# A change to a kernel

A Trainium2 kernel in raw Bass. Each change is traced through the code before it is run; then its result is given, and at the end why.

## The inputs

From the reference program:

~~~python
D_MODEL = 1024
BATCH = 1
SEQ = 1024
DEPTH = 2
D_PLE = 256
N_MIXERS = 2
GDN_HEADS = 8
GDN_DK = 128
GDN_DV = 128
GDN_CONV = 4
GDN_CHUNK = 64
GDN_QK = GDN_HEADS * GDN_DK
GDN_V = GDN_HEADS * GDN_DV
GDN_IN = 2 * GDN_QK + 2 * GDN_V + 2 * GDN_HEADS
FOX_HEADS = 16
FOX_DH = 64
FOX_BLOCK = 128
FOX_W = FOX_HEADS * FOX_DH
FOX_IN = 4 * FOX_W + FOX_HEADS
N_GDN = (DEPTH + 1) // 2
N_FOX = DEPTH // 2
DN_ALPHA = (2 * DEPTH) ** 0.25
DN_BETA = (8 * DEPTH) ** -0.25
LN_EPS = 1e-5
RMS_EPS = 1e-6
kernel_name = 'hybrid_gdn_fox_deepnorm_ple'
F32 = jnp.float32
_drawn_inputs = setup_inputs
def setup_inputs(seed: int = 0) -> dict:
    key = jax.random.key(seed)
    ks = jax.random.split(key, 20)
    nrm = jax.random.normal
    x = nrm(ks[0], (BATCH, SEQ, D_MODEL), F32)
    p = nrm(ks[1], (DEPTH, BATCH, SEQ, D_PLE), F32)
    ln_g = 1.0 + 0.02 * nrm(ks[2], (DEPTH, D_MODEL), F32)
    ln_b = 0.02 * nrm(ks[3], (DEPTH, D_MODEL), F32)
    ple_w_gate = nrm(ks[4], (DEPTH, D_MODEL, D_MODEL), F32) * D_MODEL ** -0.5
    ple_w_proj = nrm(ks[5], (DEPTH, D_PLE, D_MODEL), F32) * D_PLE ** -0.5
    gdn_w_in = nrm(ks[6], (N_GDN, D_MODEL, GDN_IN), F32) * D_MODEL ** -0.5
    gdn_conv_w = nrm(ks[7], (N_GDN, GDN_CONV, 2 * GDN_QK + GDN_V), F32) * GDN_CONV ** -0.5
    gdn_a_log = jnp.log(jax.random.uniform(ks[8], (N_GDN, GDN_HEADS), F32, 1.0, 16.0))
    dt = jnp.exp(jax.random.uniform(ks[9], (N_GDN, GDN_HEADS), F32, np.log(1e-3), np.log(1e-1)))
    gdn_dt_bias = dt + jnp.log(-jnp.expm1(-dt))
    gdn_norm_g = 1.0 + 0.02 * nrm(ks[10], (N_GDN, GDN_DV), F32)
    gdn_w_out = nrm(ks[11], (N_GDN, GDN_V, D_MODEL), F32) * (GDN_V ** -0.5) * DN_BETA
    fox_w_in = nrm(ks[12], (N_FOX, D_MODEL, FOX_IN), F32) * D_MODEL ** -0.5
    fox_b_f = jax.random.uniform(ks[13], (N_FOX, FOX_HEADS), F32, 1.0, 5.0)
    fox_q_norm_g = 1.0 + 0.02 * nrm(ks[14], (N_FOX, FOX_DH), F32)
    fox_k_norm_g = 1.0 + 0.02 * nrm(ks[15], (N_FOX, FOX_DH), F32)
    fox_w_out = nrm(ks[16], (N_FOX, FOX_W, D_MODEL), F32) * (FOX_W ** -0.5) * DN_BETA
    return {'x': x, 'p': p, 'ln_g': ln_g, 'ln_b': ln_b, 'ple_w_gate': ple_w_gate,
            'ple_w_proj': ple_w_proj, 'gdn_w_in': gdn_w_in, 'gdn_conv_w': gdn_conv_w,
            'gdn_a_log': gdn_a_log, 'gdn_dt_bias': gdn_dt_bias, 'gdn_norm_g': gdn_norm_g,
            'gdn_w_out': gdn_w_out, 'fox_w_in': fox_w_in, 'fox_b_f': fox_b_f,
            'fox_q_norm_g': fox_q_norm_g, 'fox_k_norm_g': fox_k_norm_g, 'fox_w_out': fox_w_out}
def setup_inputs(seed=0):
    import zlib
    import numpy as np
    out = dict(_drawn_inputs(seed))
    spreads = {}
    factors = {'gdn_norm_g': 8.0, 'fox_q_norm_g': 8.0, 'fox_k_norm_g': 8.0}
    for name, (base, spread) in spreads.items():
        noise = np.random.default_rng([zlib.crc32(name.encode()), seed]).standard_normal(out[name].shape)
        drawn = base * np.exp(spread * noise) if base else spread * noise
        out[name] = __import__('jax').numpy.asarray(drawn.astype(out[name].dtype))
    for name, factor in factors.items():
        out[name] = (out[name] * factor).astype(out[name].dtype)
    return out
~~~

## The kernel

This version passes the check below. Parts that the changes do not touch are left out, as marked.

~~~python
import numpy as np
from contextlib import ExitStack
import concourse.bass as bass
from concourse import mybir
F32 = mybir.dt.float32
F32R = mybir.dt.float32r
ALU = mybir.AluOpType
ACT = mybir.ActivationFunctionType
P = 128
D = 1024
T = 1024
KT = D // P
NT = T // P
HALF = 512
H = 8
DK = 128
TAPS = 4
BIG = 1e30
RMS_EPS = 1e-6
# ... lines 20 to 27 left out
    def sb(self, name, shape, dtype=F32):
        return self.enter_context(self.nc.sbuf_tensor(f"{self.name}_{name}", shape, dtype))
    def ps(self, name, shape):
        return self.enter_context(self.nc.psum_tensor(f"{self.name}_{name}", shape, F32))
    def sem(self, name):
        self.semaphores.append(self.nc.alloc_semaphore(f"{self.name}_{name}"))
        return self.semaphores[-1]
# ... lines 35 to 48 left out
    def __call__(self, instruction, signal=None, ends=True):
        if not ends:
            return
        sem = self.own if signal is None else signal
# ... lines 53 to 57 left out
        step(pool.affine_select(out=ap, in_=ap, compare_op=compare, fill=fill, base=base,
                                pattern=pattern, channel_multiplier=multiplier))
    step(pool.memset(c["ident"][:], 0.0))
    step(pool.affine_select(out=c["ident"][:], in_=c["ident"][:], compare_op=ALU.not_equal, fill=1.0, base=0,
                            pattern=[[-1, P]], channel_multiplier=1), ident_made)
# ... lines 63 to 71 left out
    step(pool.affine_select(out=view, in_=view, compare_op=ALU.not_equal, fill=-1.0, base=-1,
                            pattern=[[-2, P // 2]], channel_multiplier=1))
# ... lines 74 to 84 left out
def transpose_input(nc, x, c, xh, xl, after):
    with Phase(nc, "in") as ph:
        sb, ps, sem = ph.sb, ph.ps, ph.sem
# ... lines 88 to 125 left out
        def _(act):
            step = Step(act, act_step)
            for n in range(2 * NT):
                where, src = piece(n)
                act.wait_ge(x_turned, n + 1)
                step(act.activation(xh[where], src, ACT.Copy), high_made)
        @block.vector
        def _(dve):
            step = Step(dve, dve_step)
            for n in range(2 * NT):
                where, src = piece(n)
                dve.wait_ge(high_made, n + 1)
                step(dve.tensor_tensor(xl[where], src, xh[where].bitcast(F32), ALU.subtract), low_made)
def log_one_plus(dve, step, y, out, z2, series):
    step(dve.tensor_scalar(z2[:], y[:], 2.0, None, ALU.add))
    step(dve.reciprocal(out[:], z2[:]))
    step(dve.tensor_tensor(y[:], y[:], out[:], ALU.mult))
    step(dve.tensor_tensor(z2[:], y[:], y[:], ALU.mult))
    step(dve.tensor_scalar(series[:], z2[:], 2.0 / 17, None, ALU.mult))
    for odd in (15, 13, 11, 9, 7, 5, 3):
        step(dve.scalar_tensor_tensor(series[:], series[:], 2.0 / odd, z2[:], ALU.add, ALU.mult))
    step(dve.scalar_tensor_tensor(out[:], series[:], 2.0, y[:], ALU.add, ALU.mult))
# ... lines 148 to 153 left out
AT_FIRST = 8
AT_VALUES = 9
AT_LEVELS = 11
# ... lines 157 to 172 stand in the diff
AT_G_SUMS = 24
AT_G_ROWS = 28
def delta_net(nc, c, ring, ahead, after, xh, xl, gates, w_in, gate_bias, a_log_dram, conv_w, norm_g, g_rows_dram, qkvz_space, o_t):
    with Phase(nc, "gdn") as ph:
        sb, ps, sem = ph.sb, ph.ps, ph.sem
        w_raw = column_blocks(ring)
        w_hi = sb("w_hi", [P, 2, KT, P], F32R)
        w_lo = sb("w_lo", [P, 2, KT, P], F32R)
        raw = sb("raw", [P, 2, TAPS - 1 + T])
        qkvz = qkvz_space[:].rearrange("p (b n) t -> p b n t", b=2)
        g_rows = sb("g_bc", [P, T])
        lower = sb("lower", [P, T])
        inv = sb("inv", [P, T])
        inv_t = sb("inv_t", [P, T])
        att_t = sb("att_t", [P, T])
        y = sb("y", [P, 2, T // 4])
        k_rows = sb("k_rows", [P, T])
        v_rows = sb("v_rows", [P, T])
        eg = sb("eg", [P, T])
        squares = sb("squares", [P, T])
        rest = sb("rest", [P, P])
        v_new = sb("v_new", [P, P])
# ... lines 195 to 201 stand in the diff
        ab_hi, ab_lo = sb("ab_hi", [P, KT, 2 * H], F32R)[:], sb("ab_lo", [P, KT, 2 * H], F32R)[:]
        work = [by_head(o_t[:, 2, n * NT * H:(n + 1) * NT * H]) for n in range(6)]
        dt_bias, a_log = o_t[:, 3, 0:H], o_t[:, 3, H:2 * H]
        own_rows = o_t[0:NT * H, 4, 0:P]
        unit = [ps(f"unit{n}", [P, HALF]) for n in range(2)]
        w0, w1, w2 = ps("w0", [P, T]), ps("w1", [P, T]), ps("w2", [P, T])
        w_loaded = [sem(f"w_loaded{n}") for n in range(2)]
        g_loaded = sem("g_loaded")
        small = sem("taps_loaded")
        pool_step, act_step, dve_step = sem("gdn_pool_step"), sem("gdn_act_step"), sem("gdn_dve_step")
        w_high, w_low = sem("w_high"), sem("w_low")
# ... lines 213 to 218 stand in the diff
        k_turned, kd_made = sem("k_turned"), sem("kd_made")
        kk_made, qk_made, att_made = sem("kk_made"), sem("qk_made"), sem("att_made")
        q_decayed, inv2_made, inv2_turned, inv2_copied = sem("q_decayed"), sem("inv2_made"), sem("inv2_turned"), sem("inv2_copied")
# ... lines 222 to 225 left out
        gate_loaded, gate_high, gate_low = sem("gate_loaded"), sem("gate_high"), sem("gate_low")
        ab_product, ab_copied, ab_turned = sem("ab_product"), sem("ab_copied"), sem("ab_turned")
        exp_beta, exp_alpha, abs_made, g_made = sem("exp_beta"), sem("exp_alpha"), sem("abs_made"), sem("g_made")
# ... lines 229 to 234 stand in the diff
        def chunk(n):
            return slice(n * P, (n + 1) * P)
        @block.sync
        def _(sp):
# ... lines 239 to 243 left out
            sp.dma_start(ab_raw, w_in[:, 4 * H * DK:4 * H * DK + 2 * H].rearrange("(k p) n -> p k n", p=P)
# ... lines 245 to 271 left out
        def _(pool):
            step = Step(pool, pool_step)
            def low_part(j):
                pool.wait_ge(w_high, j + 1)
                step(pool.tensor_tensor(w_lo[:, j % 2], w_raw[:, j % 2], w_hi[:, j % 2].bitcast(F32),
                                        ALU.subtract), w_low)
            low_part(0)
            for it in range(H + 1):
                p = it - 1
# ... lines 281 to 291 stand in the diff
                        q = qkvz[:, p % 2, 0]
                        step(pool.tensor_tensor(q, q, eg[:], ALU.mult), q_decayed)
        @block.tensor
        def _(pe):
            def project(it, s):
                u, k = s // KT, s % KT
                n, j, half = 8 * it + u, 4 * it + u // 2, u % 2
                if k == 0:
                    pe.wait_ge(w_low, j + 1)
                    if n >= 2:
                        pe.wait_ge(unit_taken, n - 1)
                out, ts = unit[n % 2][:], slice(half * HALF, (half + 1) * HALF)
                pe.matmul(out, w_hi[:, j % 2, k, :], xh[:, k, ts], start=(k == 0), stop=False)
                pe.matmul(out, w_hi[:, j % 2, k, :], xl[:, k, ts], start=False, stop=False)
                mm = pe.matmul(out, w_lo[:, j % 2, k, :], xh[:, k, ts], start=False, stop=(k == KT - 1))
                if k == KT - 1:
                    mm.then_inc(unit_made, 1)
            def gate_work(s):
                if s == AT_GATES:
                    pe.wait_ge(gate_low, 1)
                    for half in range(2):
                        out, ts = w2[0:2 * H, half * HALF:(half + 1) * HALF], slice(half * HALF, (half + 1) * HALF)
                        for k in range(KT):
                            pe.matmul(out, ab_hi[:, k], xh[:, k, ts], start=(k == 0), stop=False)
                            pe.matmul(out, ab_hi[:, k], xl[:, k, ts], start=False, stop=False)
                            mm = pe.matmul(out, ab_lo[:, k], xh[:, k, ts], start=False, stop=(k == KT - 1))
                    mm.then_inc(ab_product, 1)
                if s == AT_GATES_TURNED:
                    pe.wait_ge(ab_copied, 1)
                    for n in range(NT):
                        mm = pe.transpose(w0[:, n * 2 * H:(n + 1) * 2 * H], ab_rows[:, chunk(n)],
                                          c["ident"][0:2 * H, 0:2 * H])
                    mm.then_inc(ab_turned, 1)
                if s == AT_G_SUMS:
                    pe.wait_ge(g_made, 1)
                    g = work[5].rearrange("p c h -> p (c h)")
                    pe.matmul(w1[:, 0:NT * H], c["tri"][:], g, start=True, stop=True)
                    pe.matmul(w1[:, HALF:HALF + NT * H], c["ones"][:], g, start=True, stop=True).then_inc(g_summed, 1)
# ... lines 330 to 333 left out
            def keep_warm(s):
                if s < AT_FIRST:
                    return
                if s == AT_FIRST:
                    pe.wait_ge(unit_taken, 8 * H)
                pe.matmul(unit[s % 2][:], w_hi[:, 0, 0, :], xh[:, 0, 0:HALF], start=True, stop=True)
            def column_sums(outs, src, signal):
                for half, out in enumerate(outs):
# ... lines 342 to 345 left out
                for n in chunks:
                    mm = pe.transpose(out[:, chunk(n)], src[:, chunk(n)], c["ident"][:])
                mm.then_inc(signal, 1)
# ... lines 349 to 355 stand in the diff
                        mm = pe.matmul(w2[:, chunk(n)], k[:, chunk(n)], k[:, chunk(n)], start=True, stop=True)
                    mm.then_inc(kk_made, 1)
                if s == AT_QK:
                    for n in range(NT):
                        mm = pe.matmul(w1[:, chunk(n)], k[:, chunk(n)], q[:, chunk(n)], start=True, stop=True)
# ... lines 361 to 365 left out
                if s == AT_KEYS:
                    if p:
                        pe.wait_ge(o_rms, p)
                    turn(w0, k, k_turned, range(NT))
                if s == AT_VALUES:
                    pe.wait_ge(v_ready, p + 1)
                    pe.wait_ge(att_made, p + 1)
# ... lines 373 to 380 stand in the diff
                    for g in range(2):
                        if what == 0:
                            if level == 0:
# ... lines 384 to 391 left out
                        if what == 1:
# ... lines 393 to 397 left out
                            for n in range(4):
                                mm = pe.matmul(w1[:, g * HALF + 64 * n:g * HALF + 64 * n + 64],
# ... lines 400 to 402 left out
                        if what == 2 and level < LEVELS - 1:
# ... lines 404 to 406 left out
                            turn(w0, inv_t, t_turned, range(4 * g, 4 * g + 4))
                n, what = (s - AT_CHUNKS) // 3, (s - AT_CHUNKS) % 3
                if 0 <= n < NT and s >= AT_CHUNKS:
                    if what == 0:
# ... lines 411 to 413 left out
                        pe.matmul(w0[:, chunk(n)], state[:, n % 2], q[:, chunk(n)], start=True, stop=False)
# ... lines 415 to 419 left out
                    if what == 2:
                        pe.wait_ge(vn_made, NT * p + n + 1)
                        pe.matmul(w1[:, 0:P], k_rows[:, chunk(n)], v_new[:], start=True, stop=True).then_inc(ds_made, 1)
                        pe.matmul(w0[:, chunk(n)], v_new[:], att_t[:, chunk(n)], start=False, stop=True
                                  ).then_inc(o_made, 1)
            for it in range(H + 1):
                for s in range(STEPS):
                    if it == 0:
                        gate_work(s)
                    if it < H:
                        project(it, s)
                    else:
# ... lines 432 to 443 stand in the diff
        def _(act):
            step = Step(act, act_step)
            def high_part(j):
# ... lines 447 to 452 left out
                step(act.activation(w_hi[:, j % 2], w_raw[:, j % 2], ACT.Copy), w_high)
            def take_unit(it, u):
                n, block_n, half = 8 * it + u, 3 * it + u // 2, u % 2
                act.wait_ge(unit_made, n + 1)
                if u >= 6:
                    if it >= 2:
                        act.wait_ge(o_done, it - 1)
                    step(act.activation(qkvz[:, it % 2, 3, half * HALF:(half + 1) * HALF], unit[n % 2][:], ACT.Copy),
                         unit_taken)
# ... lines 462 to 464 left out
                at = TAPS - 1 + half * HALF
                step(act.activation(raw[:, block_n % 2, at:at + HALF], unit[n % 2][:], ACT.Copy), unit_taken)
            def gate_work(s):
# ... lines 468 to 470 left out
                if s == AT_GATES_TURNED:
                    nc.scalar.preload_act_table_set("natural_log_exp_and_others")
                    act.wait_ge(ab_turned, 1)
                    turned = w0[:, 0:2 * NT * H].rearrange("p (c h) -> p c h", h=2 * H)
                    step(act.activation(work[0], turned[:, :, 0:H], ACT.Exp, scale=-1.0), exp_beta)
# ... lines 476 to 478 left out
                if s == AT_G_SUMS:
# ... lines 480 to 482 left out
                    step(act.activation(gates["last"][:], by_head(w1[:, HALF:HALF + NT * H]), ACT.Exp), g_exps)
# ... lines 484 to 486 left out
            def root(out, sums, signal, scale, bias):
                nc.scalar.preload_act_table_set("natural_log_exp_and_others")
                for half, part in enumerate(sums):
                    step(act.activation(out[:, half * HALF:(half + 1) * HALF], part, ACT.Ln, bias=bias,
                                        scale=scale))
                step(act.activation(out[:], out[:], ACT.Exp, scale=-0.5), signal)
            def own_work(h, s):
                q, k = qkvz[:, h % 2, 0], qkvz[:, h % 2, 1]
                if s == AT_SILU:
                    act.wait_ge(conv_made, 6 * h + 4)
# ... lines 497 to 511 stand in the diff
                    act.wait_ge(exponents, 2 * h + 2)
                    step(act.activation(att_t[:], att_t[:], ACT.Exp), decays)
                if s == AT_EG:
                    if h:
                        act.wait_ge(o_done, h)
                    step(act.activation(eg[:], g_rows[:], ACT.Exp), eg_made)
# ... lines 518 to 521 left out
            for it in range(H + 1):
                p = it - 1
                for s in range(STEPS):
# ... lines 525 to 529 left out
                        gate_work(s)
                    if it < H:
                        own_work(it, s)
                    if p < 0:
# ... lines 534 to 540 stand in the diff
                            step(act.activation(k_rows[:, chunk(n)], w0[:, chunk(n)], ACT.Copy,
                                                scale=gates["k_decay"][:, n, p:p + 1]),
                                 kd_made, n == NT - 1)
# ... lines 544 to 548 left out
                    if s == AT_VALUES:
                        act.wait_ge(v_turned, p + 1)
                        for n in range(NT):
                            step(act.activation(v_rows[:, chunk(n)], w1[:, chunk(n)], ACT.Copy,
                                                scale=gates["beta"][:, n, p:p + 1]),
                                 bv_made, n == NT - 1)
                    level, what = (s - AT_LEVELS) // 3, (s - AT_LEVELS) % 3
                    if 0 <= level < LEVELS - 1 and what == 2:
                        for g in range(2):
                            act.wait_ge(t_turned, 10 * p + 2 * level + g + 1)
                            step(act.activation(inv[:, g * HALF:(g + 1) * HALF], w0[:, g * HALF:(g + 1) * HALF],
                                                ACT.Copy), t_copied)
                    if s == AT_O_TAKE:
                        act.wait_ge(o_made, NT * p + NT // 2)
                        step(act.activation(o_t[:, p, 0:HALF], w0[:, 0:HALF], ACT.Copy), o_taken)
                    if s == AT_O_SQUARES:
                        act.wait_ge(o_made, NT * p + NT)
                        step(act.activation(o_t[:, p, HALF:T], w0[:, HALF:T], ACT.Copy), o_taken)
                        step(act.activation(eg[:], o_t[:, p], ACT.Square), o_squared)
                if it < H:
                    take_unit(it, 7)
                    v, z = qkvz[:, it % 2, 2], qkvz[:, it % 2, 3]
                    act.wait_ge(conv_made, 6 * it + 6)
                    step(act.activation(v, v, ACT.Silu), v_ready)
                    step(act.activation(z, z, ACT.Silu), z_ready)
        @block.vector
        def _(dve):
# ... lines 576 to 582 stand in the diff
            def gate_work(s):
                if s == AT_GATES_TURNED:
                    dve.wait_ge(exp_beta, 1)
                    step(dve.tensor_scalar(work[0], work[0], 1.0, None, ALU.add))
                    step(dve.reciprocal(gates["beta"][:], work[0]))
                    turned = w0[:, 0:2 * NT * H].rearrange("p (c h) -> p c h", h=2 * H)
                    step(dve.tensor_tensor(work[3], turned[:, :, H:2 * H],
                                           dt_bias.unsqueeze(1).to_broadcast([P, NT, H]), ALU.add))
                    step(dve.scalar_tensor_tensor(work[1], work[3], -1.0, work[3], ALU.mult, ALU.min), abs_made)
                    dve.wait_ge(exp_alpha, 1)
                    log_one_plus(dve, step, work[2], work[1], work[4], work[0])
                    step(dve.scalar_tensor_tensor(work[0], work[3], 0.0, work[1], ALU.max, ALU.add))
                    step(dve.scalar_tensor_tensor(work[5], work[0], -1.0,
                                                  a_log.unsqueeze(1).to_broadcast([P, NT, H]),
                                                  ALU.mult, ALU.mult), g_made)
                if s == AT_G_SUMS:
                    dve.wait_ge(g_summed, 1)
                    step(dve.tensor_copy(gates["g"][:], by_head(w1[:, 0:NT * H])), g_copied)
                    step(dve.tensor_tensor(work[0], by_head(w1[:, HALF:HALF + NT * H]), gates["g"][:], ALU.subtract),
                         g_copied)
                    dve.wait_ge(g_exps, 1)
                    step(dve.scalar_tensor_tensor(gates["neg_beta_eg"][:], gates["neg_beta_eg"][:], -1.0,
                                                  gates["beta"][:], ALU.mult, ALU.mult))
            def convolve(it, u, part):
                kind, half = u // 2, u % 2
                if part == 0:
                    dve.wait_ge(unit_taken, 8 * it + u + 1)
                src = raw[:, (3 * it + kind) % 2]
                out = qkvz[:, it % 2, kind, half * HALF:(half + 1) * HALF]
# ... lines 612 to 614 left out
                if part == 0:
                    step(dve.tensor_scalar(out, shifted, weight, None, ALU.mult))
                else:
                    step(dve.scalar_tensor_tensor(out, shifted, weight, out, ALU.mult, ALU.add),
# ... lines 619 to 632 left out
            def head_work(p, s):
                if s == AT_KK:
                    dve.wait_ge(kk_made, p + 1)
                    dve.wait_ge(decays, 2 * p + 1)
                    for g in range(2):
                        for n in range(4 * g, 4 * g + 4):
                            step(dve.scalar_tensor_tensor(lower[:, chunk(n)], w2[:, chunk(n)],
                                                          gates["beta"][:, n, p:p + 1], lower[:, chunk(n)],
                                                          ALU.mult, ALU.mult), None, n % 4 == 3)
                        four = slice(g * HALF, (g + 1) * HALF)
                        view = lambda ap: ap[:, four].rearrange("p (n t) -> p n t", n=4)
                        step(dve.tensor_tensor(view(inv), view(lower), c["odd_below"][:].unsqueeze(1).to_broadcast(
                            [P, 4, P]), ALU.mult))
                        step(dve.tensor_tensor(view(inv), view(inv), c["ident"][:].unsqueeze(1).to_broadcast(
                            [P, 4, P]), ALU.add), inv2_made)
                if s == AT_VALUES:
                    step(dve.memset(state[:, 0], 0.0), s_made)
                if s == AT_O_NORM:
                    dve.wait_ge(o_rms, p + 1)
                    dve.wait_ge(z_ready, p + 1)
                    step(dve.scalar_tensor_tensor(o_t[:, p], o_t[:, p], gain[:, 0:1], eg[:], ALU.mult, ALU.mult))
                    step(dve.tensor_tensor(o_t[:, p], o_t[:, p], qkvz[:, p % 2, 3], ALU.mult), o_done)
                if s == AT_QK:
                    dve.wait_ge(qk_made, p + 1)
                    dve.wait_ge(decays, 2 * p + 2)
                    step(dve.tensor_tensor(att_t[:, 0:HALF], w1[:, 0:HALF], att_t[:, 0:HALF], ALU.mult))
                    step(dve.tensor_tensor(att_t[:, HALF:T], w1[:, HALF:T], att_t[:, HALF:T], ALU.mult), att_made)
                level, what = (s - AT_LEVELS) // 3, (s - AT_LEVELS) % 3
                if 0 <= level < LEVELS:
                    for g in range(2):
                        four = slice(g * HALF, g * HALF + 256)
                        if what == 0:
                            dve.wait_ge(y_product, 12 * p + 2 * level + g + 1)
                            mask = c["level_mask"][:, level].unsqueeze(1).to_broadcast([P, 4, P // 2])
                            step(dve.tensor_tensor(y[:, g].rearrange("p (n t) -> p n t", n=4),
                                                   w2[:, four].rearrange("p (n t) -> p n t", n=4), mask, ALU.mult),
                                 y_made)
                        if what == 1:
                            dve.wait_ge(x_product, 12 * p + 2 * level + g + 1)
                            x = right_halves(inv_t[:, g * HALF:(g + 1) * HALF], level)
                            step(dve.tensor_tensor(x, x, as_blocks(w1[:, four], level), ALU.add), x_made)
                n, what = (s - AT_CHUNKS) // 3, (s - AT_CHUNKS) % 3
                if 0 <= n < NT and s >= AT_CHUNKS:
                    if what == 0:
                        dve.wait_ge(ks_made, NT * p + n + 1)
                        step(dve.scalar_tensor_tensor(rest[:], w2[:, 0:P], gates["neg_beta_eg"][:, n, p:p + 1],
                                                      v_rows[:, chunk(n)], ALU.mult, ALU.add), rest_made)
# ... lines 680 to 682 left out
                    if what == 2:
                        dve.wait_ge(ds_made, NT * p + n + 1)
                        step(dve.scalar_tensor_tensor(state[:, (n + 1) % 2], state[:, n % 2],
                                                      gates["last"][:, n, p:p + 1], w1[:, 0:P], ALU.mult, ALU.add),
# ... lines 687 to 698 left out
def mixer_out(nc, c, ring, ahead, after, o, turned, residual, w_out, ln_g, ln_b, w_hi, w_lo, x1, name):
    with Phase(nc, name) as ph:
        sb, ps, sem = ph.sb, ph.ps, ph.sem
# ... lines 702 to 708 left out
        rstd, eps = sb("rstd", [P, 2]), sb("eps", [P, 1])
# ... lines 710 to 861 left out
def gated_embedding(nc, c, ring, ahead, after, x1, p_emb, w_gate, w_proj, out_dram, xh, xl, stored, name):
    KP = p_emb.shape[1] // P
    with Phase(nc, name) as ph:
        sb, ps, sem = ph.sb, ph.ps, ph.sem
        RAW, KW = 2, KP + KT
        w_raw = ring
        w_hi, w_lo = sb("w_hi", [P, KW, D], F32R), sb("w_lo", [P, KW, D], F32R)
# ... lines 869 to 1049 left out
        def _(dve):
# ... lines 1051 to 1062 left out
            def add(t, half):
# ... lines 1064 to 1099 left out
FH = 16
DH = 64
PAIRS = FH // 2
# ... lines 1103 to 1105 left out
def fox_values(nc, c, ring, ahead, after, xh, xl, w_in, b_f, c_rows, values, gate_z):
    with Phase(nc, "fv") as ph:
        sb, ps, sem = ph.sb, ph.ps, ph.sem
        RAW, PANELS = 4, 4
        w_raw = value_blocks(ring)
        w_hi, w_lo = sb("w_hi", [P, 2, KT, HALF], F32R), sb("w_lo", [P, 2, KT, HALF], F32R)
# ... lines 1112 to 1146 left out
        def _(pe):
            def multiply(n, t, k):
# ... lines 1149 to 1151 left out
                pe.matmul(bank[t][:], xh[:, k, ts], w_hi[:, b, k], start=(k == 0), stop=False)
                pe.matmul(bank[t][:], xh[:, k, ts], w_lo[:, b, k], start=False, stop=False)
                mm = pe.matmul(bank[t][:], xl[:, k, ts], w_hi[:, b, k], start=False, stop=(k == KT - 1))
# ... lines 1155 to 1161 left out
            for n in range(1, PANELS):
                pe.wait_ge(w_low, (n + 1) * KT)
                for t in range(NT):
                    if n == 1 and t == 1:
                        pe.wait_ge(taken, NT)
                        pe.wait_ge(f_low, 1)
                        for k in range(KT):
                            for half in range(2):
                                out, ts = bank[NT - 2 + half][0:FH], slice(half * HALF, (half + 1) * HALF)
                                pe.matmul(out, f_hi[:, k], xh[:, k, ts], start=(k == 0), stop=False)
                                pe.matmul(out, f_hi[:, k], xl[:, k, ts], start=False, stop=False)
                                mm = pe.matmul(out, f_lo[:, k], xh[:, k, ts], start=False, stop=(k == KT - 1))
# ... lines 1174 to 1200 left out
        def _(act):
            step = Step(act, act_step)
            def high(m):
# ... lines 1204 to 1210 left out
                step(act.activation(w_hi[:, n % 2, k], w_raw[:, m % RAW], ACT.Copy), w_high)
# ... lines 1212 to 1238 left out
        def _(dve):
            step = Step(dve, dve_step)
            def low(m):
                n, k = m // KT, m % KT
                dve.wait_ge(w_high, m + 1)
                step(dve.tensor_tensor(w_lo[:, n % 2, k], w_raw[:, m % RAW], w_hi[:, n % 2, k].bitcast(F32),
# ... lines 1245 to 1251 left out
            step(dve.tensor_tensor(work[0][:], small_bank, bias[:].unsqueeze(1).to_broadcast([P, NT, FH]), ALU.add))
            step(dve.scalar_tensor_tensor(work[1][:], work[0][:], -1.0, work[0][:], ALU.mult, ALU.min), abs_made)
# ... lines 1254 to 1258 left out
            dve.wait_ge(c_summed, 1)
            step(dve.tensor_scalar(work[4][:], small_bank, -1.0, None, ALU.mult), c_ready)
            for m in range(3 * KT, PANELS * KT):
                low(m)
F_STEPS = 32
AT_SUMS = 1
AT_Q_SQUARES = 20
AT_ITEMS = 7
ITEMS = 2 * NT
LAG_TURN, LAG_OUT = 2, 3
def fox_attention(nc, c, ring, ahead, after, xh, xl, w_in, q_gain, k_gain, c_rows, values, gate_z):
    with Phase(nc, "fa") as ph:
        sb, ps, sem = ph.sb, ph.ps, ph.sem
        w_raw = column_blocks(ring)
        w_hi, w_lo = sb("w_hi", [P, 2, KT, P], F32R), sb("w_lo", [P, 2, KT, P], F32R)
        qk = sb("qk", [P, 2, 2, T])
        root = sb("root", [P, 2, T])
        decay = sb("decay", [P, 2, T])
        probs = sb("probs", [P, 3, T])
        probs_t = sb("probs_t", [P, 2, T])
# ... lines 1279 to 1282 left out
        eps = sb("eps", [P, 1])
        unit = [ps(f"unit{n}", [P, HALF]) for n in range(2)]
        scores, turned = ps("scores", [P, T]), ps("turned", [P, T])
# ... lines 1286 to 1291 left out
        w_high, w_low, unit_made, unit_taken = sem("w_high"), sem("w_low"), sem("unit_made"), sem("unit_taken")
        squared, summed, normed = sem("squared"), sem("summed"), sem("normed")
# ... lines 1294 to 1316 left out
        def _(sp):
# ... lines 1318 to 1321 left out
            for n, g in enumerate((q_gain, k_gain)):
# ... lines 1323 to 1325 left out
            for it in range(PAIRS + 1):
                if it >= 1:
                    for head in range(2):
# ... lines 1329 to 1334 left out
                        if it < PAIRS and 2 * it + head + 2 < 2 * PAIRS:
# ... lines 1336 to 1339 left out
            sp.wait_ge(w_low, 2 * PAIRS)
            after.start(sp)
        @block.gpsimd
        def _(pool):
            step = Step(pool, pool_step)
            step(pool.memset(eps[:], RMS_EPS))
# ... lines 1346 to 1352 left out
            for j in range(2 * PAIRS):
                pool.wait_ge(w_high, j + 1)
                step(pool.tensor_tensor(w_lo[:, j % 2], w_raw[:, j % 2], w_hi[:, j % 2].bitcast(F32),
                                        ALU.subtract), w_low)
        @block.tensor
        def _(pe):
            def project(it, s):
                u, k = s // KT, s % KT
                n, j, half = 4 * it + u, 2 * it + u // 2, u % 2
                if k == 0:
                    pe.wait_ge(w_low, j + 1)
                    if n >= 2:
                        pe.wait_ge(unit_taken, n - 1)
                out, ts = unit[n % 2][:], slice(half * HALF, (half + 1) * HALF)
                pe.matmul(out, w_hi[:, j % 2, k, :], xh[:, k, ts], start=(k == 0), stop=False)
                pe.matmul(out, w_hi[:, j % 2, k, :], xl[:, k, ts], start=False, stop=False)
                mm = pe.matmul(out, w_lo[:, j % 2, k, :], xh[:, k, ts], start=False, stop=(k == KT - 1))
                if k == KT - 1:
                    mm.then_inc(unit_made, 1)
            def score(p, n):
                head, i = item(n)
                m = ITEMS * p + n
                if n == 0:
                    pe.wait_ge(normed, p + 1)
# ... lines 1377 to 1381 left out
                for at in range(0, width, HALF):
                    end = min(width, at + HALF)
                    pe.matmul(place(n)[:, at:end], q, k[:, at:end], start=True, stop=(end < width))
# ... lines 1385 to 1396 left out
            def weigh(p, n):
# ... lines 1398 to 1402 left out
                    pe.wait_ge(result_used, m)
                col = (2 * p + head) * DH
                for b in range(i + 1):
# ... lines 1406 to 1415 stand in the diff
                for s in range(F_STEPS):
                    if it < PAIRS:
                        project(it, s)
                    if p < 0:
                        continue
                    if s == AT_SUMS:
                        for kind in range(2):
                            pe.wait_ge(squared, 2 * p + kind + 1)
# ... lines 1424 to 1429 left out
                            for half in range(2):
                                ts = slice(half * HALF, (half + 1) * HALF)
                                mm = pe.matmul(out[:, ts], halves[:], root[:, kind, ts], start=True, stop=True)
                            mm.then_inc(summed, 1)
# ... lines 1434 to 1443 stand in the diff
        def _(act):
            step = Step(act, act_step)
            def high_part(j):
# ... lines 1447 to 1452 left out
                step(act.activation(w_hi[:, j % 2], w_raw[:, j % 2], ACT.Copy), w_high)
            def take_unit(it, u):
                n = 4 * it + u
                act.wait_ge(unit_made, n + 1)
                step(act.activation(qk[:, it % 2, u // 2, u % 2 * HALF:(u % 2 + 1) * HALF], unit[n % 2][:], ACT.Copy),
                     unit_taken)
            high_part(0)
            act.wait_ge(ready, 1)
            for it in range(PAIRS + 1):
                p = it - 1
                for s in range(F_STEPS):
                    if it < PAIRS and s % 16 == 4 and 2 * it + s // 16 + 1 < 2 * PAIRS:
                        high_part(2 * it + s // 16 + 1)
                    if it < PAIRS and s % 8 == 0 and s:
                        take_unit(it, s // 8 - 1)
                    if it < PAIRS and s == AT_Q_SQUARES:
                        if it:
                            act.wait_ge(normed, it)
                        step(act.activation(root[:, 0], qk[:, it % 2, 0], ACT.Square), squared)
                    if p < 0:
                        continue
                    if s == AT_SUMS:
                        nc.scalar.preload_act_table_set("natural_log_exp_and_others")
                        for kind in range(2):
                            act.wait_ge(summed, 2 * p + kind + 1)
                            step(act.activation(root[:, kind], (scores, turned)[kind][:], ACT.Ln, bias=eps[:, 0:1],
                                                scale=1.0 / DH))
                            step(act.activation(root[:, kind], root[:, kind], ACT.Exp, scale=-0.5), roots)
# ... lines 1481 to 1495 left out
                if it < PAIRS:
                    take_unit(it, 3)
                    step(act.activation(root[:, 1], qk[:, it % 2, 1], ACT.Square), squared)
        @block.vector
        def _(dve):
            step = Step(dve, dve_step)
            dve.wait_ge(small, 64)
            step(dve.tensor_scalar(gains[:, 0:1], gains[:, 0:1], DH ** -0.5, None, ALU.mult))
            for it in range(1, PAIRS + 1):
                p = it - 1
                for s in range(F_STEPS):
                    if s == AT_SUMS:
                        for kind in range(2):
                            dve.wait_ge(roots, 2 * p + kind + 1)
                            step(dve.scalar_tensor_tensor(qk[:, p % 2, kind], qk[:, p % 2, kind], gains[:, kind:kind + 1],
                                                          root[:, kind], ALU.mult, ALU.mult), normed if kind else None)
                    for e in items_of(s):
                        if e < ITEMS:
# ... lines 1514 to 1520 left out
                            step(dve.tensor_tensor_reduce(probs[:, m % 3, blocks(i)], place(e)[:, blocks(i)],
                                                          decay[:, head, blocks(i)], 1.0, -3e38, ALU.add, ALU.max,
                                                          peak), biased)
                            step(dve.tensor_scalar(peak, peak, -1.0, None, ALU.mult), topped)
                        n = e - LAG_TURN
                        if 0 <= n < ITEMS:
# ... lines 1527 to 1530 left out
                            at = HALF if i >= NT // 2 else 0
                            there = slice(at, (i + 1) * P)
                            step(dve.tensor_copy(probs_t[:, m % 2, there], turned[:, there]), flip_d)
                        n = e - LAG_OUT
                        if 0 <= n < ITEMS:
# ... lines 1536 to 1542 left out
                            step(dve.scalar_tensor_tensor(z, result[:, 0:DH], inverse, z, ALU.mult, ALU.mult),
                                 result_used)
def build_program(nc, a, out):
    g_rows = nc.dram_tensor("g_rows_scratch", (NT * H, P), F32, kind="Internal").ap()
    c_rows = nc.dram_tensor("c_rows_scratch", (NT * FH, P), F32, kind="Internal").ap()
    x2 = nc.dram_tensor("x2_scratch", (T, D), F32, kind="Internal").ap()
    with ExitStack() as ctx:
        x2_stored = ctx.enter_context(nc.semaphore("x2_stored"))
        output_stored = ctx.enter_context(nc.semaphore("output_stored"))
        sb = lambda n, s, d=F32: ctx.enter_context(nc.sbuf_tensor(n, s, d))
        c = {n: sb(n, [P, P]) for n in ("ident", "tri", "ones")}
        part_hi, part_lo = sb("part_hi", [P, KT, T], F32R), sb("part_lo", [P, KT, T], F32R)
        x1 = sb("x1", [P, NT, D])
# ... lines 1556 to 1559 left out
        def columns(w, starts):
            return [(column_blocks(ring)[:, n], w[:, at:at + P].rearrange("(k p) n -> p k n", p=P))
                    for n, at in enumerate(starts)]
        def rows(w):
            return [(ring[:, n], w[n * P:(n + 1) * P, :]) for n in range(2)]
        to_gdn = ahead("gdn", columns(gdn_in, (0, H * DK)))
        to_mix = [ahead(f"m{n}", rows(w)) for n, w in enumerate((a["gdn_w_out"][0], a["fox_w_out"][0]))]
# ... lines 1567 to 1570 left out
        with ExitStack() as gdn:
            sb1 = lambda n, s, d=F32: gdn.enter_context(nc.sbuf_tensor(n, s, d))
            o_t = sb1("o_t", [P, H, T])
            with ExitStack() as masks:
# ... lines 1575 to 1580 left out
                delta_net(nc, c, ring, to_gdn, to_mix[0], part_hi, part_lo, gates, gdn_in, a["gdn_dt_bias"][0],
                          a["gdn_a_log"][0], a["gdn_conv_w"][0], a["gdn_norm_g"][0], g_rows,
                          x1, o_t)
            mixer_out(nc, c, ring, to_mix[0], to_ple[0], o_t, False, a["x"][0], a["gdn_w_out"][0], a["ln_g"][0], a["ln_b"][0],
# ... lines 1585 to 1598 left out
def kernel(**inputs):
# ... lines 1600 to 1609 left out
    out = nc.dram_tensor("out_0_dram", (1, T, D), F32, kind="ExternalOutput").ap()
# ... lines 1611 to 1613 left out
~~~

## The check

Each version is built for the chip and then run in the instruction-level simulator with its race detector on. The run must end, and the outputs must be finite and agree with the reference within bounds. A version can fail by a data race, a semaphore race, a deadlock, NaN or inf, wrong values, a read of memory that it has not written, or a refusal by the build. The simulator fills memory that was never written with NaN and refuses most reads of bytes that still belong to an earlier tile.

## Change 1, to the kernel above

~~~diff
--- before.py
+++ after.py
@@ -157,16 +157,14 @@
 AT_CHUNKS = 29
 AT_O_TAKE = 41
 AT_SILU = 41
-AT_Q_SUMS = 44
-AT_Q_NORM = 48
-AT_K_SQUARES = 49
-AT_K_SUMS = 51
+AT_K_SUMS = 45
+AT_K_NORM = 49
+AT_Q_SQUARES = 51
 AT_O_SQUARES = 53
-AT_K_NORM = 54
 AT_DECAYS = 55
-AT_O_SUMS = 61
+AT_O_SUMS = 59
 AT_EXP = 60
-AT_O_NORM = 63
+AT_O_NORM = 62
 AT_EG = 63
 AT_GATES = 2
 AT_GATES_TURNED = 6
@@ -195,7 +193,7 @@
         state = sb("state", [P, 2, P])
         taps = sb("taps", [P, TAPS, 3 * H])
         gain = sb("gain", [P, 1])
-        eps, q_eps = sb("gdn_eps", [P, 1]), sb("q_eps", [P, 1])
+        eps, o_eps = sb("gdn_eps", [P, 1]), sb("o_eps", [P, 1])
         by_head = lambda ap: ap.rearrange("p (c h) -> p c h", h=H)
         ab_rows = o_t[0:2 * H, 0]
         ab_raw = o_t[:, 1, 0:KT * 2 * H].rearrange("p (k h) -> p k h", k=KT)
@@ -213,6 +211,7 @@
         unit_made, unit_taken, conv_made = sem("unit_made"), sem("unit_taken"), sem("conv_made")
         z_ready, v_ready, squared = sem("z_ready"), sem("v_ready"), sem("squared")
         v_turned, bv_made = sem("v_turned"), sem("bv_made")
+        o_added = sem("o_added")
         o_squared, o_summed, o_rms, o_done = sem("o_squared"), sem("o_summed"), sem("o_rms"), sem("o_done")
         summed, norms, normed = sem("summed"), sem("norms"), sem("normed")
         exponents, decays, eg_made = sem("exponents"), sem("decays"), sem("eg_made")
@@ -229,6 +228,8 @@
         g_summed, g_copied, g_turned, g_exps = sem("g_summed"), sem("g_copied"), sem("g_turned"), sem("g_exps")
         rows_made, g_out = sem("rows_made"), sem("g_out")
         block = ph.enter_context(nc.Block())
+        def q_squares(h):
+            return o_t[:, h + 1] if h + 1 < H else squares[:]
         def columns(j):
             head, kind = j // 4, j % 4
             return slice(kind * H * DK + head * DK, kind * H * DK + (head + 1) * DK)
@@ -281,11 +282,13 @@
                 for s in range(STEPS):
                     if it < H and s % 16 == 4 and 4 * it + s // 16 + 1 < 4 * H:
                         low_part(4 * it + s // 16 + 1)
-                    for kind, at in enumerate((AT_Q_NORM, AT_K_NORM)):
-                        if it < H and s == at:
-                            pool.wait_ge(norms, 2 * it + kind + 1)
-                            step(pool.tensor_tensor(qkvz[:, it % 2, kind], qkvz[:, it % 2, kind], squares[:], ALU.mult),
-                                 normed)
+                    if it < H and s == AT_K_NORM:
+                        k = qkvz[:, it % 2, 1]
+                        pool.wait_ge(norms, it + 1)
+                        step(pool.tensor_tensor(k, k, squares[:], ALU.mult), normed)
+                    if 0 <= p < H and s == AT_O_SQUARES:
+                        pool.wait_ge(o_squared, p + 1)
+                        step(pool.tensor_tensor(eg[:], eg[:], q_squares(p), ALU.add), o_added)
                     if 0 <= p < H and s == AT_QK:
                         pool.wait_ge(qk_made, p + 1)
                         pool.wait_ge(eg_made, p + 1)
@@ -349,7 +352,7 @@
             def head_work(p, s):
                 q, k, v = (qkvz[:, p % 2, n] for n in range(3))
                 if s == AT_KK:
-                    pe.wait_ge(normed, 2 * p + 2)
+                    pe.wait_ge(normed, p + 1)
                     if p:
                         pe.wait_ge(s_made, 9 * p)
                     for n in range(NT):
@@ -373,8 +376,8 @@
                     turn(w1, v, v_turned, range(NT))
                 if s == AT_O_SUMS:
                     if p + 1 < H:
-                        pe.wait_ge(norms, 2 * p + 4)
-                    pe.wait_ge(o_squared, p + 1)
+                        pe.wait_ge(norms, p + 2)
+                    pe.wait_ge(o_added, p + 1)
                     column_sums((w0[:, 0:HALF], w0[:, HALF:T]), eg, o_summed)
                 level, what = (s - AT_LEVELS) // 3, (s - AT_LEVELS) % 3
                 if 0 <= level < LEVELS:
@@ -432,12 +435,9 @@
                         keep_warm(s)
                     if it >= 1:
                         head_work(it - 1, s)
-                    if it < H and s in (AT_Q_SUMS, AT_K_SUMS):
-                        kind = int(s == AT_K_SUMS)
-                        pe.wait_ge(squared, 2 * it + kind + 1)
-                        if kind:
-                            pe.wait_ge(norms, 2 * it + 1)
-                        elif it:
+                    if it < H and s == AT_K_SUMS:
+                        pe.wait_ge(squared, it + 1)
+                        if it:
                             pe.wait_ge(o_taken, 2 * it - 1)
                         column_sums((w1[:, HALF:T], w0[:, 0:HALF]), squares, summed)
         @block.scalar
@@ -497,15 +497,15 @@
                     step(act.activation(q, q, ACT.Silu))
                     step(act.activation(k, k, ACT.Silu))
                     if h:
-                        act.wait_ge(normed, 2 * h)
-                    step(act.activation(squares[:], q, ACT.Square), squared)
-                if s == AT_K_SQUARES:
-                    act.wait_ge(normed, 2 * h + 1)
+                        act.wait_ge(normed, h)
                     step(act.activation(squares[:], k, ACT.Square), squared)
-                if s in (AT_Q_SUMS, AT_K_SUMS):
-                    act.wait_ge(summed, 2 * h + int(s == AT_K_SUMS) + 1)
-                    kind = int(s == AT_K_SUMS)
-                    root(squares, (w1[:, HALF:T], w0[:, 0:HALF]), norms, (DK, 1.0)[kind], (q_eps, eps)[kind][:, 0:1])
+                if s == AT_K_SUMS:
+                    act.wait_ge(summed, h + 1)
+                    root(squares, (w1[:, HALF:T], w0[:, 0:HALF]), norms, 1.0, eps[:, 0:1])
+                if s == AT_Q_SQUARES:
+                    if h == H - 1:
+                        act.wait_ge(normed, H)
+                    step(act.activation(q_squares(h), q, ACT.Square, scale=DK * RMS_EPS ** 0.5))
                 if s == AT_EXP:
                     act.wait_ge(exponents, 2 * h + 1)
                     step(act.activation(lower[:], lower[:], ACT.Exp, scale=-1.0), decays)
@@ -534,7 +534,7 @@
                         continue
                     if s == AT_O_SUMS:
                         act.wait_ge(o_summed, p + 1)
-                        root(eg, (w0[:, 0:HALF], w0[:, HALF:T]), o_rms, 1.0 / DK, eps[:, 0:1])
+                        root(eg, (w0[:, 0:HALF], w0[:, HALF:T]), o_rms, 1.0 / DK, o_eps[:, 0:1])
                     if s == AT_KEYS:
                         act.wait_ge(k_turned, p + 1)
                         for n in range(NT):
@@ -576,7 +576,7 @@
             step = Step(dve, dve_step)
             step(dve.memset(raw[:, :, 0:TAPS - 1], 0.0))
             step(dve.memset(eps[:], RMS_EPS))
-            step(dve.memset(q_eps[:], RMS_EPS * DK))
+            step(dve.memset(o_eps[:], RMS_EPS * RMS_EPS * DK))
             dve.wait_ge(gate_high, 1)
             step(dve.tensor_tensor(ab_lo, ab_raw, ab_hi.bitcast(F32), ALU.subtract), gate_low)
             dve.wait_ge(small, 16 * (TAPS + 1))
@@ -1406,10 +1406,6 @@
                     mm = pe.matmul(result[:, 0:DH], probs_t[:, m % 2, b * P:(b + 1) * P], values[:, b, col:col + DH],
                                    start=(b == 0), stop=(b == i))
                 mm.then_inc(result_made, 1)
-            def keep_warm(it):
-                if it == PAIRS:
-                    pe.wait_ge(unit_taken, 4 * PAIRS)
-                    pe.matmul(unit[0][:], w_hi[:, 0, 0, :], xh[:, 0, 0:HALF], start=True, stop=True)
             pe.wait_ge(ready, 1)
             for it in range(PAIRS + 1):
                 p = it - 1
@@ -1434,10 +1430,8 @@
                     for e in items_of(s):
                         if e < ITEMS:
                             score(p, e)
-                            keep_warm(it)
                         if 0 <= e - LAG_TURN < ITEMS:
                             turn(p, e - LAG_TURN)
-                            keep_warm(it)
                         if 0 <= e - LAG_OUT < ITEMS:
                             weigh(p, e - LAG_OUT)
         @block.scalar
~~~

### Trace

1. The hunks, in order.
 - Constants: `AT_Q_SUMS`, `AT_Q_NORM` and `AT_K_SQUARES` go. `AT_K_SUMS = 45`, `AT_K_NORM = 49`, `AT_Q_SQUARES = 51`, `AT_O_SUMS = 59` and `AT_O_NORM = 62` are set.
 - `q_eps` becomes `o_eps`, [P,1].
 - New semaphore `o_added`.
 - New helper `q_squares(h)`: `o_t[:, h + 1]`, or `squares` for h = 7.
 - Pool: one norm multiply per head (k); new add of `q_squares(p)` into `eg`.
 - PE: waits renumbered on `normed`, `norms`, `squared`; `o_added` replaces `o_squared`; one column sum per head into `w1[:, HALF:T]` and `w0[:, 0:HALF]`.
 - ACT: k is squared at SILU, one root, a q Square into `q_squares(h)`; the o root takes `o_eps`.
 - DVE: memset of `o_eps`.
 - fox: the `keep_warm` helper and its two calls go.

2. Algebra of the deferred q norm. The old q factor was r = (DK·Σq² + DK·eps)^-0.5. With unnormalised o', rms norm of r·o' equals o'/sqrt(mean(o'²) + eps/r²), and eps/r² = eps·DK·Σq² + eps²·DK. The new sum holds o'² + DK²·eps·q², from `scale=DK * RMS_EPS ** 0.5`; the root's `1.0 / DK` gives mean(o'²) + DK·eps·Σq², and `o_eps` holds `RMS_EPS * RMS_EPS * DK`, 1.28e-10. The formula agrees, provided q is the finished SiLU output when it is squared.

3. Counts. `squared`, `summed`, `norms` and `normed` now rise once per head. KK for head p waits `normed` p+1. O_SUMS for p waits `norms` p+2, which is head p+1's root, made at s = 45 of the same trip. ACT's reuse of `squares` at head h waits `normed` h. For h = 1 that is 1, the first k multiply. These agree.

4. PSUM for the K sums. On trip it, `pe.wait_ge(o_taken, 2 * it - 1)` covers the first-half take of head it-1 at s = 41: for it = 1 the value is 1, for it = 7 it is 13. Chunks 4 to 7 write the other bank of w0. O_SUMS then rewrites w0 after `norms` and after `o_added`, which follows `o_squared` and so the second-half take. No bank meets two engines here.

5. Does the pool's add into `eg` conflict? ACT writes `eg` with signal `o_squared`; the pool waits p+1, adds, and signals `o_added`; PE waits for that; ACT's root follows `o_summed`. DVE reads at O_NORM and `o_done` guards AT_EG. All operands are SBUF, fp32 and [128,1024], so the instruction is legal on GpSimd.

6. Where does `own_work` place the q Square? The test is `if s == AT_Q_SQUARES:`. A module-level name is looked up when the function runs. The new line sets it to 51, but further down the file, before `fox_attention`, stands `AT_Q_SQUARES = 20`, also unindented. Both assignments run at import; `delta_net` runs later, from `build_program`. The value seen inside `delta_net` is therefore 20, not 51. The other new constants have no second assignment among the printed lines.

7. Trip it = 0, h = 0, with the value 20. ACT reaches s = 20 before `AT_SILU = 41`. The only wait printed in the block is for `h == H - 1`, so none applies. It issues `step(act.activation(q_squares(h), q, ACT.Square, ...))`, reading all 1024 columns of `qkvz[:, 0, 0]`.

8. Who writes those columns then? DVE's `convolve(0, u, part)`, u = 0 and 1, writes `qkvz[:, it % 2, kind, half * HALF:...]` with kind 0, first by `tensor_scalar`, then by `scalar_tensor_tensor` in place. Part 0 starts with `dve.wait_ge(unit_taken, 8 * it + u + 1)`, so half 1 begins only after ACT's take of unit 1. The ACT loop that calls `take_unit` for u < 7 is left out. Even with that take before s = 20, the signal runs from ACT to DVE. The return signal is `conv_made`, and the printed ACT waits for it stand at `AT_SILU` (`6 * h + 4`) and at the end of the trip (`6 * it + 6`).

9. Could an unseen wait order it? Lines 447 to 452 (`high_part`), 462 to 464 (`take_unit`) and the loop's 525 to 529 are left out. Units 0 and 1 fill the first of two `raw` slots, so a slot-reuse wait there has no reason to cover q of the current head. Nothing printed makes ACT hold for the current head's q convolution before s = 41. The read at s = 20 and DVE's in-place tap writes are unordered. If ACT gets there before DVE's first tap on q, in either half, it reads bytes in `x1`'s space that may never have been written, which would be a G-type report. The fixed fact is the missing order.

10. Destination at s = 20 on it = 0: `o_t[:, 1]`, which holds `ab_raw` in its first 128 columns. DVE reads `ab_raw` for `gate_low`; PE's gate matmuls wait `gate_low`, and ACT's `act.wait_ge(ab_turned, 1)` at s = 6 follows the turned product. That read is over. On it = 1 and 2 the slots held `work`, `dt_bias` and `a_log`, finished in trip 0. Slot p is rewritten by O_TAKE at it = p+1, after `o_summed` for head p-1, hence after the pool's read. The destinations close.

11. Trip it = 7, h = 7. At s = 20 ACT executes `act.wait_ge(normed, H)`, value 8. The eighth `normed` comes from the pool at s = 49 of trip 7 after `pool.wait_ge(norms, it + 1)`, value 8. The eighth `norms` comes from ACT's own root at s = 45 of trip 7, behind the blocked wait. ACT waits for itself for ever. With the intended 51 the wait would have been met; with 20 it is a certain deadlock.

12. Middle trip, it = 3: ACT at s = 20 reads `qkvz[:, 1, 0]`, again beside the convolution of head 3. Even where timing let the taps finish, q would be squared before SiLU. That enters the o norm scaled by eps, a small numerical effect.

13. fox: the removed helper held `pe.wait_ge(unit_taken, 4 * PAIRS)` and a matmul into `unit[0]`. Nothing printed in `fox_attention` reads that result. Fox's own `AT_Q_SQUARES` stays 20. No fault is seen there.

14. Weighing. The shadowed constant makes two faults. The unordered read of q by ACT against DVE's convolution is met in trip 0. The self-wait on `normed` is certain, but met only in trip 7. A race detector that is on during the run should report the first, so a data race is the likeliest outcome. The deadlock is the main alternative, and an uninitialised read a smaller one.

Verdict before the run: it fails with a data race (chance of passing: 2 in 100).

### Result

The version failed with a data race.

~~~text
RaceCondition: Single-core race (core 0)
READ(x1) without proper synchronization with prior op WRITE(x1) which is DVE instruction #42, but this READ is only synchronized with DVE instructions through #24.
Prior Instruction I-6242 : DVE TensorScalarPtr wait:S[gdn_gdn_dve_step]>=22 out=[dt.float32@x1_set:[[8192, 128], [1, 512]]] in=[dt.float32@gdn_raw_set+1:[[2054, 128], [1, 512]], dt.float32@gdn_taps_set+24:[[96, 128], [1, 1]], dt.float32@x1_set:[[8192, 128], [1, 512]]] op0=AluOpType.mult reverse0=False op1=AluOpType.add reverse1=False apply_transpose=False is_tensor_scalar_addr=False is_scalar_tensor_tensor=True is_tensor_tensor_scan=False negate_second_output=False  update:S[gdn_gdn_dve_step]++1
Current Instruction I-4986 : ACT Activation wait:S[gdn_w_high]>=3 out=[dt.float32@o_t_set+1024:[[8192, 128], [1, 1024]]] in=[dt.float32@x1_set:[[8192, 128], [1, 1024]], 0, 0.128, 0] func=ActivationFunctionType.Square  update:S[gdn_gdn_act_step]++1
~~~

## Trying a fix

Step 6 found it. In the message, I-4986 is ACT's Square, scaled 0.128, into `o_t` at 1024; it reads `x1` synchronized only through DVE #24, while I-6242, the convolution's write, is #42. The name `AT_Q_SQUARES` needs separate values for the two phases.

~~~diff
--- before.py
+++ after.py
@@ -160,5 +160,5 @@
 AT_K_SUMS = 45
 AT_K_NORM = 49
-AT_Q_SQUARES = 51
+AT_GDN_Q_SQUARES = 51
 AT_O_SQUARES = 53
 AT_DECAYS = 55
@@ -503,5 +503,5 @@
                     act.wait_ge(summed, h + 1)
                     root(squares, (w1[:, HALF:T], w0[:, 0:HALF]), norms, 1.0, eps[:, 0:1])
-                if s == AT_Q_SQUARES:
+                if s == AT_GDN_Q_SQUARES:
                     if h == H - 1:
                         act.wait_ge(normed, H)
~~~

The Square now comes at s = 51, behind `conv_made` and the SiLU at 41, so the convolution is ordered before it. At h = 7 the eighth `norms` at 45 precedes the wait on `normed`, so the self-wait goes too. Fox keeps 20. No count or allocation moves. What remains open is the deferred norm's arithmetic in the simulator and the left-out waits; the printed orders for `eg`, `squares` and `o_t` close. Chance of passing: 90 in 100.

The patched version passed the check.

The run confirms the rename: race detector quiet, run ended, outputs within bounds, so the deferred norm's arithmetic, which the forecast left open, agrees with the reference within those bounds for these inputs; it was not run on a chip. The patch cures the fault: `delta_net` reads 51 and fox keeps 20. It adds no wait and gives up no part of the change. No other printed constant shows the same slip. No run tested the fox hunk alone.

## Why change 1 failed

A module-level name has one binding, and Python looks it up when the function runs, so the last assignment in the file holds for every phase called after import. That is a rule of Python, not of the chip.

Before the change only fox used `AT_Q_SQUARES`; the gdn code squared q inside the `AT_SILU` block, behind its `conv_made` wait.

A chip would be harmed too: the Trainium skill's architecture page says engines run in parallel and synchronize only through semaphores.

The trace in hindsight. The trace's verdict was right. Step 6 decided it, and steps 7 to 9 followed it to ACT's early read.

Step 9 rested partly on left-out lines ("has no reason to cover"); the message settles that doubt, since it shows ACT's order on DVE ending before the tap. The pair is the in-place tap of step 8, not a read of never-written bytes.

The second fault, step 11's `act.wait_ge(normed, H)` at s = 20 of trip 7, was not reached in the failing run. The patched version lacks it and ran to the end.

To carry over. When a change adds a module-level constant to a file holding several phases, search the whole file for a second assignment of that name, and retrace waits and reads with the value that is bound when the function runs.
